# A change to a kernel

A Trainium2 kernel in Tile for eight cores. Each change is traced through the code before it is run; then its result is given, and at the end why.

## The inputs

From the reference program:

~~~python
D_MODEL = 1024
BATCH = 1
SEQ = 256
DEPTH = 2
HEAD_DIM = 64
ATT_WIDTH = D_MODEL // 2
ATT_HEADS = ATT_WIDTH // HEAD_DIM
SG_WIDTH = D_MODEL // 4
SG_GROUPS = 4
SG_GROUP_DIM = SG_WIDTH // SG_GROUPS
CONV_WIDTH = D_MODEL // 4
MIX_WIDTH = ATT_WIDTH + SG_WIDTH + CONV_WIDTH
Q_OFF = 0
K_OFF = Q_OFF + ATT_WIDTH
V_OFF = K_OFF + ATT_WIDTH
SGU_OFF = V_OFF + ATT_WIDTH
SGV_OFF = SGU_OFF + SG_WIDTH
CA_OFF = SGV_OFF + SG_WIDTH
CG_OFF = CA_OFF + CONV_WIDTH
IN_COLS = CG_OFF + CONV_WIDTH
MOBA_BLOCK = 256
MOBA_TOPK = 3
Q_CHUNK = 128
SG_CHUNK = 128
CONV_TAPS = 31
ROPE_THETA = 10000.0
N_EXPERTS = 16
N_EXPERT_GROUPS = 4
EXPERTS_PER_GROUP = N_EXPERTS // N_EXPERT_GROUPS
TOP_K = 2
D_EXPERT = D_MODEL // 2
LN_EPS = 1e-5
NEG = -1e30
DEEPNORM_ALPHA = (2.0 * DEPTH) ** 0.25
DEEPNORM_BETA = (8.0 * DEPTH) ** -0.25
kernel_name = "hymba_moba_gmlp_conformer_grouped_moe"
_drawn_inputs = setup_float32
def setup_float32(seed: int = 0) -> dict:
    key = jax.random.key(0)
    ks = jax.random.split(key, 24)
    f32 = jnp.float32
    nrm = lambda k, shape, sc: jax.random.normal(k, shape, f32) * sc
    gain = lambda k, shape: 1.0 + 0.02 * jax.random.normal(k, shape, f32)
    return {
        "x": jax.random.normal(ks[0], (BATCH, SEQ, D_MODEL), f32),
        "ln_in_g": gain(ks[1], (D_MODEL,)),
        "ln_in_b": nrm(ks[2], (D_MODEL,), 0.02),
        "w_in": nrm(ks[3], (DEPTH, D_MODEL, IN_COLS), D_MODEL ** -0.5),
        "w_out": nrm(ks[4], (DEPTH, MIX_WIDTH, D_MODEL), MIX_WIDTH ** -0.5 * DEEPNORM_BETA),
        "sg_ln_g": gain(ks[5], (DEPTH, SG_WIDTH)),
        "sg_ln_b": nrm(ks[6], (DEPTH, SG_WIDTH), 0.02),
        "sg_w": nrm(ks[7], (DEPTH, SG_GROUPS, SG_CHUNK, SG_CHUNK), SG_CHUNK ** -0.5),
        "sg_b": gain(ks[8], (DEPTH, SG_GROUPS, SG_CHUNK)),
        "conv_w": nrm(ks[9], (DEPTH, CONV_TAPS, CONV_WIDTH), CONV_TAPS ** -0.5),
        "conv_b": nrm(ks[10], (DEPTH, CONV_WIDTH), 0.02),
        "conv_ln_g": gain(ks[11], (DEPTH, CONV_WIDTH)),
        "conv_ln_b": nrm(ks[12], (DEPTH, CONV_WIDTH), 0.02),
        "ln_mix_g": gain(ks[13], (DEPTH, D_MODEL)),
        "ln_mix_b": nrm(ks[14], (DEPTH, D_MODEL), 0.02),
        "w_router": nrm(ks[15], (D_MODEL, N_EXPERTS), D_MODEL ** -0.5),
        "router_bias": nrm(ks[16], (N_EXPERTS,), 0.01),
        "w_gate": nrm(ks[17], (DEPTH, N_EXPERTS, D_MODEL, D_EXPERT), D_MODEL ** -0.5),
        "w_up": nrm(ks[18], (DEPTH, N_EXPERTS, D_MODEL, D_EXPERT), D_MODEL ** -0.5),
        "w_down": nrm(ks[19], (DEPTH, N_EXPERTS, D_EXPERT, D_MODEL), D_EXPERT ** -0.5 * DEEPNORM_BETA),
        "ln_ffn_g": gain(ks[20], (DEPTH, D_MODEL)),
        "ln_ffn_b": nrm(ks[21], (DEPTH, D_MODEL), 0.02),
    }
def setup_float32(seed=0):
    import zlib
    import numpy as np
    out = dict(_drawn_inputs(seed))
    spreads = {}
    factors = {'sg_ln_g': 14.596,
     'sg_ln_b': 17.202,
     'sg_b': 4.627,
     'conv_b': 3.012,
     'conv_ln_g': 4.413,
     'conv_ln_b': 8.0}
    for name, (base, spread) in spreads.items():
        noise = np.random.default_rng([zlib.crc32(name.encode()), seed]).standard_normal(out[name].shape)
        drawn = base * np.exp(spread * noise) if base else spread * noise
        out[name] = __import__('jax').numpy.asarray(drawn.astype(out[name].dtype))
    for name, factor in factors.items():
        out[name] = (out[name] * factor).astype(out[name].dtype)
    return out
def setup_inputs():
    return {k: jnp.asarray(v).astype(jnp.bfloat16) for k, v in setup_float32(0).items()}
~~~

## The kernel

This version passes the check below. Parts that the changes do not touch are left out, as marked.

~~~python
import numpy as np
import ml_dtypes
from concourse import mybir
import concourse.bass as bass
BF = mybir.dt.bfloat16
F32 = mybir.dt.float32
I32 = mybir.dt.int32
ALU = mybir.AluOpType
ACTF = mybir.ActivationFunctionType
AX = mybir.AxisListType
GROUPS = [list(range(8))]
ALL = ("core_a", "core_b", "hbm")
ALPHA = float((2.0 * 2) ** 0.25)
# ... lines 14 to 24 left out
def _consts():
    bf = ml_dtypes.bfloat16
    ident = np.eye(128, dtype=np.float32)
# ... lines 28 to 32 left out
    cb = np.concatenate([ident, ones / 1024.0, ones / 256.0, ones, cmask, tri, iota], axis=1).astype(bf)
# ... lines 34 to 39 left out
    rope = np.concatenate(
        [np.concatenate([c64 * 0.125, c64], 0), np.concatenate([s64 * 0.125, s64], 0)], axis=1
    ).astype(np.float32)
    pid, t, hf, c, r, p = np.ogrid[:8, :32, :2, :2, :4, :16]
    m = (c == pid // 4) & (32 * r + 16 * hf + p <= 32 * (pid % 4) + t)
    return cb, rope, m.reshape(256, 256).astype(np.float32).astype(bf)
def kernel(tc, ins, outs):
# ... lines 47 to 51 left out
    pid = nc.partition_id()
    with (
        tc.sbuf_pool(name="cst", bufs=1) as cp,
        tc.sbuf_pool(name="wts", bufs=1) as wp,
        tc.sbuf_pool(name="act", bufs=1) as ap,
        tc.sbuf_pool(name="tmp", bufs=1) as tp,
        tc.psum_pool(name="ps", bufs=8) as pp,
        tc.manual_schedule(engines={mybir.EngineType.Activation, mybir.EngineType.PE, mybir.EngineType.DVE, mybir.EngineType.Pool}),
    ):
        V, S, G, T = nc.vector, nc.scalar, nc.gpsimd, nc.tensor
        def ps(shape, dt=F32):
            return pp.tile(shape, dt, name="ps", tag="ps")
        DEP = mybir.DependencyInfo(mybir.DependencyClass.Sync, mybir.DependencyReason.DATA)
        def load(out, in_, after=None):
            d = nc.sync.dma_start(out=out, in_=in_)
# ... lines 67 to 73 stand in the diff
        ident, o1024, o256, ones, cmask, tri, iota = (cb[:, i * 128 : (i + 1) * 128] for i in range(7))
        pa0 = cp.tile([16, 128], BF, name="pa0")
        load(pa0[0:8, :], ins["ln_in_g"][:].rearrange("(r c) -> r c", c=128))
        load(pa0[8:16, :], ins["ln_in_b"][:].rearrange("(r c) -> r c", c=128))
        pb = cp.tile([124, 128], BF, name="pb")
        locs = {}
        def load_loc(l, parts, after=None):
            if l not in locs:
                locs[l] = wp.tile([128, 8, 1024], BF, name=f"loc{l}", tag="loc")
            w = ins["w_in"][l].rearrange("(k p) c -> p k c", p=128)
            for i in parts:
                load(locs[l][:, :, i * 256 : (i + 1) * 256], w[:, :, 1536 + i * 256 : 1792 + i * 256], after)
        def load_qkv(l, after=None):
            w = ins["w_in"][l].rearrange("(k p) c -> p k c", p=128)
            qk = wp.tile([128, 8, 2, 64], BF, name=f"qk{l}", tag="qk")
            load(qk[:, :, 0, :], w[:, :, bass.ds(pid * 64, 64)], after)
            load(qk[:, :, 1, :], w[:, :, bass.ds(pid * 64 + 512, 64)], after)
            qs = wp.tile([128, 8, 2, 64], BF, name=f"qs{l}", tag="qs")
            v = wp.tile([128, 8, 2, 64], BF, name=f"wv{l}", tag="wv")
            load(v[:, :, 0, :], w[:, :, bass.ds(pid * 64 + 1024, 64)], after)
# ... lines 94 to 100 left out
        def load_out(l, parts, after=None):
            if l not in wos:
                wos[l] = wp.tile([128, 8, 1024], BF, name=f"wo{l}", tag="wo")
            w = ins["w_out"][l].rearrange("(k p) c -> p k c", p=128)
# ... lines 105 to 119 stand in the diff
        paC = cp.tile([64, 128], BF, name="paC")
        rw = cp.tile([1, 272], BF, name="rw")
        wr_b = cp.tile([128, 8, 16], BF, name="wr_b")
        sgw = ap.tile([32, 2, 4, 128], BF, name="sgw", tag="fr1")
        tril = cp.tile([32, 256], BF, name="tril")
        rope = cp.tile([128, 2, 256], F32, name="rope")
        off = {}
        r = 0
        for n in ("sg_ln_g", "sg_ln_b", "conv_ln_g", "conv_ln_b", "conv_b", "ln_mix_g", "ln_mix_b", "ln_ffn_g", "ln_ffn_b"):
            off[n] = r
            r += 16 if n.startswith("ln") else 4
        nrow = r
        def load_rows(names, tr):
            for n in names:
                m = 16 if n.startswith("ln") else 4
                o = off[n]
                t_, o = (paA, o) if o < 20 else (paC, o - 20)
                dst = t_[o : o + m, :]
# ... lines 138 to 145 left out
        def bcast(apx, n):
            return apx.unsqueeze(1).to_broadcast([128, n, apx.shape[-1]])
        class Norm:
# ... lines 149 to 158 left out
            def sums(self):
                self.st = ps([128, 64])
                for k in range(self.n):
                    T.matmul(self.st[:], self.o, self.zz[:, k].rearrange("p a t -> p (a t)"), start=(k == 0), stop=(k == self.n - 1))
            def rstd(self):
                self.var = tp.tile([128, 32], F32, name=f"var{self.nm}")
                S.activation(self.var[:], self.st[:, 0:32], ACTF.Square)
                V.tensor_tensor(self.var[:], self.st[:, 32:64], self.var[:], op=ALU.subtract)
                S.activation(self.var[:], self.var[:], ACTF.Ln, bias=epst[:, self.eps : self.eps + 1])
                S.activation(self.var[:], self.var[:], ACTF.Exp, scale=-0.5)
            def center(self):
                self.d = tp.tile([128, self.n, 32], F32, name=f"d{self.nm}")
                V.tensor_tensor(self.d[:], self.z, bcast(self.st[:, 0:32], self.n), op=ALU.subtract)
                V.tensor_tensor(self.d[:], self.d[:], self.g, op=ALU.mult)
            def scale(self):
# ... lines 174 to 187 stand in the diff
        def diag_pool(dg, l, h, begin, end):
            for j in range(begin, end, 4):
                m = min(4, end - j)
                G.tensor_tensor(
                    dg[:, h, j : j + m, :],
                    ident.unsqueeze(1).to_broadcast([128, m, 128]),
                    taps(l, h)[:, j : j + m].unsqueeze(2).to_broadcast([128, m, 128]),
                    op=ALU.mult,
                )
        def diag_dve(dg, l, h, begin):
# ... lines 198 to 203 stand in the diff
            T.transpose(tx[:, k, :], x_sb[:, k * 128 : (k + 1) * 128], ident[0:32, 0:32])
        h_own = ap.tile([128, 8, 32], F32, name="h_own0", tag="h_own")
        hb = ap.tile([128, 8, 32], BF, name="hb0", tag="hb")
        xz = ap.tile([128, 8, 32], F32, name="xz", tag="z")
        V.tensor_copy(xz[:], tx[:])
        ln = Norm(xz[:], 8, o1024, (pT0[:, 0:8], pT0[:, 8:16]), "8")
        ln.squares()
        t = ps([128, 16], BF)
        T.transpose(t[:], pa0[:], ident[0:16, 0:16])
        V.tensor_copy(pT0[:], t[:])
# ... lines 214 to 219 stand in the diff
        ln.center()
        ln.scale()
        gate = ln.shift(hb[:])
        ln.shift(h_own[:])
        S.preload_act_table_set("exp_and_others")
        pT = cp.tile([128, 84], F32, name="pT")
        wrg = cp.tile([128, 2, 8, 16], F32, name="wrg")
        gwb = cp.tile([32, 4, 16], F32, name="gwb")
        rbias = cp.tile([32, 16], F32, name="rbias")
        wsT = cp.tile([128, 2, 4, 2, 32], BF, name="wsT")
        nident = cp.tile([32, 32], F32, name="nident")
        def prm(name, l, n=8):
            return pT[:, off[name] + n * l : off[name] + n * l + n]
        def prepare_rows(pa, o, n):
# ... lines 234 to 256 stand in the diff
        def prepare_router():
            wrx = tp.tile([128, 8, 16], F32, name="wrx")
            for l in range(2):
                V.tensor_tensor(wrg[:, l], wr_b[:], prm("ln_mix_g", l).unsqueeze(2).to_broadcast([128, 8, 16]), op=ALU.mult)
                V.tensor_tensor(wrx[:], wr_b[:], prm("ln_mix_b", l).unsqueeze(2).to_broadcast([128, 8, 16]), op=ALU.mult)
                V.tensor_reduce(wsum[:, l, :], wrg[:, l].rearrange("p k e -> p e k"), axis=AX.X, op=ALU.add)
                V.tensor_reduce(wsum[:, 2 + l, :], wrx[:].rearrange("p k e -> p e k"), axis=AX.X, op=ALU.add)
        def router_rows():
            t = ps([32, 80])
# ... lines 266 to 283 stand in the diff
            S.activation(hl[:, :, 0, :], h_own[:], ACTF.Copy)
            V.tensor_tensor(hl[:, :, 1, :], h_own[:], hb[:], op=ALU.subtract)
            if l == 0:
                G.memset(gr[:, 0], 0.0)
                diag_pool(diag, 0, 0, 8, 24)
                diag_dve(diag, 0, 1, 15)
            def own_cols(base, n):
                p = ps([128, n, 2, 32])
                for m in range(n):
                    for k in range(8):
                        T.matmul(p[:, m].rearrange("p a t -> p (a t)"), loc[:, k, base + m * 128 : base + (m + 1) * 128], hl[:, k].rearrange("p a t -> p (a t)"), start=(k == 0), stop=(k == 7))
                return p
            def join(nm, p, n):
                o = ap.tile([128, n, 32], F32, name=nm, tag=nm)
                V.tensor_copy(o[:], p[:, :, 1, :])
                V.tensor_tensor(o[:], o[:], p[:, :, 0, :], op=ALU.add)
                return o
            def gelu_poly(o, x):
                V.tensor_scalar(o[:], o[:], 0.044715, 1.0, op0=ALU.mult, op1=ALU.add)
# ... lines 303 to 308 stand in the diff
            vv = join("vv", pvv, 2)
# ... lines 310 to 326 stand in the diff
            G.tensor_copy(gw[:, :, :, 32:64], gs_[:])
            if l == 0:
                diag_pool(diag, 0, 1, 0, 15)
                G.memset(onef[:], 1.0)
                G.tensor_scalar(nident[:], ident[0:32, 0:32], -1.0, None, op0=ALU.mult)
                prepare_mixer()
                arrange_qkv(qkv, V.tensor_copy)
# ... lines 334 to 343 stand in the diff
            lnv.squares()
            if l == 0:
# ... lines 346 to 352 stand in the diff
            V.tensor_tensor(kT[:], rt[64:128, 0, :], rt[64:128, 1, :], op=ALU.add)
# ... lines 354 to 361 stand in the diff
            V.tensor_copy(gw[:, :, :, 0:32], gr[:, bass.ds(pid, 1)].rearrange("p o a b t -> p (o a) b t"))
            lnv.center()
            lnv.scale()
            sc = ps([128, 384])
            T.matmul(sc[:, 0:128], ident, cmask, start=True, stop=False)
            T.matmul(sc[:, 0:128], qT[:, 0:128], kT[:, 0:128], start=False, stop=True)
            T.matmul(sc[:, 256:384], ident, cmask, start=True, stop=False)
            T.matmul(sc[:, 256:384], qT[:, 128:256], kT[:, 128:256], start=False, stop=True)
            T.matmul(sc[:, 128:256], qT[:, 128:256], kT[:, 0:128], start=True, stop=True)
            nm = tp.tile([128, 2], F32, name="nm")
            V.tensor_reduce(nm[:, 0:1], sc[:, 0:128], axis=AX.X, op=ALU.max, negate=True)
            V.tensor_reduce(nm[:, 1:2], sc[:, 128:384], axis=AX.X, op=ALU.max, negate=True)
            vn = ap.tile([128, 2, 32], F32, name="vn", tag="vn")
            lnv.shift(vn[:])
            vhl = ap.tile([128, 2, 2, 32], BF, name="vhl", tag="vhl")
            split(vhl[:, 0], vhl[:, 1], vn[:])
            cv = ps([128, 2, 2, 32])
            def conv(h, begin=0, end=31):
                for j in range(begin, end):
                    T.matmul(cv[:, h], diag[:, h, j, :], gw[:, h, :, 2 + j : 34 + j], start=(j == 0), stop=(j == 30))
            conv(0)
# ... lines 383 to 389 stand in the diff
            vtp = ps([32, 2, 256], BF)
            for a in range(2):
# ... lines 392 to 436 stand in the diff
            lnc = Norm(zc[:], 2, o256, (prm("conv_ln_g", l, 2), prm("conv_ln_b", l, 2)), "c")
            lnc.squares()
            lnc.sums()
            if l == 0:
                puu = own_cols(0, 2)
                mixer_rows()
                diag = wp.tile([128, 2, 31, 128], BF, name="dg1", tag="dg")
                diag_pool(diag, 1, 0, 0, 31)
            uu = join("uu", puu, 2)
            gsu = ap.tile([128, 2, 32], F32, name="gsu", tag="gsu")
            V.tensor_tensor(gsu[:], uu[:], uu[:], op=ALU.mult)
            gelu_poly(gsu, uu)
            lnc.rstd()
            S.activation(gsu[:], gsu[:], ACTF.Exp, scale=-2.0 * C_GELU)
            pm = [ps([128, 32]) for _ in range(2)]
            for g in range(4):
                o = pm[g // 2][(g % 2) * 64 : (g % 2) * 64 + 64, :]
# ... lines 454 to 459 stand in the diff
            hc = ap.tile([128, 2, 32], F32, name="hc", tag="hc")
            lnc.shift(hc[:])
            V.tensor_scalar(gsu[:], gsu[:], 1.0, None, op0=ALU.add)
            V.reciprocal(gsu[:], gsu[:])
            th = ap.tile([128, 2, 32], F32, name="th", tag="th")
            S.activation(th[:], hc[:], ACTF.Exp, scale=-1.0)
            V.tensor_scalar(th[:], th[:], 1.0, None, op0=ALU.add)
            V.reciprocal(th[:], th[:])
            V.tensor_tensor(gsu[:], gsu[:], uu[:], op=ALU.mult)
            V.tensor_tensor(th[:], th[:], hc[:], op=ALU.mult)
            ysf = ap.tile([128, 2, 32], F32, name="ysf", tag="ysf")
            for h in range(2):
                V.tensor_tensor(ysf[:, h, :], pm[h][:], gsu[:, h, :], op=ALU.mult)
            split(yh[:, 2:4, 0, :], yh[:, 2:4, 1, :], th[:])
# ... lines 474 to 476 left out
            wo = wos[l]
# ... lines 478 to 488 left out
            for i in range(4):
                for d in range(8):
                    T.matmul(mx[:, d, 0, :], wo[:, i, d * 128 : (d + 1) * 128], yt[:, i, :], start=False, stop=(i == 3 and d == 7), skip_group_check=True)
# ... lines 492 to 495 left out
            V.scalar_tensor_tensor(z[:], h_own[:], ALPHA, mx[:, :, 0, :], op0=ALU.mult, op1=ALU.add)
            V.tensor_tensor(z[:], z[:], mx[:, :, 1, :], op=ALU.add)
            h_mid = ap.tile([128, 8, 32], F32, name="h_mid", tag="h_mid")
            hmb = ap.tile([128, 8, 32], BF, name="hmb", tag="hb")
            ln = Norm(z[:], 8, o1024, (prm("ln_mix_g", l), prm("ln_mix_b", l)), "8")
            ln.squares()
            ln.sums()
# ... lines 503 to 536 stand in the diff
            V.tensor_tensor(pr6[:, :, 0:2], b4[:, :, 0:2], b4[:, :, 2:4], op=ALU.add)
            V.tensor_tensor(pr6[:, :, 2:4], b22[:, :, :, 0], b22[:, :, :, 1], op=ALU.add)
            V.tensor_tensor(pr6[:, :, 4:5], b4[:, :, 0:1], b4[:, :, 3:4], op=ALU.add)
            V.tensor_tensor(pr6[:, :, 5:6], b4[:, :, 1:2], b4[:, :, 2:3], op=ALU.add)
            gs = tp.tile([32, 4], F32, name="gs")
            V.tensor_reduce(gs[:], pr6[:], axis=AX.X, op=ALU.max)
            gm = tp.tile([32, 1], F32, name="gm")
            V.tensor_reduce(gm[:], gs[:], axis=AX.X, op=ALU.max)
            pen = tp.tile([32, 4], F32, name="pen")
            V.tensor_scalar(pen[:], gs[:], gm[:], -1e9, op0=ALU.is_lt, op1=ALU.mult)
            mb = tp.tile([32, 16], F32, name="mb")
            V.tensor_tensor(mb[:].rearrange("p (g e) -> p g e", e=4), b4, pen[:].unsqueeze(2).to_broadcast([32, 4, 4]), op=ALU.add)
            m8 = tp.tile([32, 8], F32, name="m8")
# ... lines 550 to 569 stand in the diff
            V.tensor_copy(gsel[:], gall)
            pp_ = ps([128, 2, 2])
            T.matmul(pp_[:].rearrange("p c e -> p (c e)"), tri, mk[:].rearrange("p c e -> p (c e)"), start=True, stop=False, skip_group_check=True)
            T.matmul(pp_[:, 1, :], ones, mk[:, 0, :], start=False, stop=True, skip_group_check=True)
            pos = tp.tile([128, 4], F32, name="pos")
            V.scalar_tensor_tensor(pos[:], pp_[:].rearrange("p c e -> p (c e)"), 1.0, mk[:].rearrange("p c e -> p (c e)"), op0=ALU.add, op1=ALU.mult)
            pcnt = ps([1, 2])
            T.matmul(pcnt[:], ones[:, 0:1], mk[:, 0, :], start=True, stop=False)
            T.matmul(pcnt[:], ones[:, 0:1], mk[:, 1, :], start=False, stop=True)
            cnt = tp.tile([1, 1], I32, name="cnt")
            def gather(p):
                ps_ = pos
                if p:
                    ps_ = tp.tile([128, 4], F32, name="posp")
                    V.tensor_scalar(ps_[:], pos[:], -64.0 * p, None, op0=ALU.add)
                Sl = ap.tile([128, 2, 2, 64], BF, name="Sl", tag=f"Sl{min(p, 1)}")
                V.tensor_tensor(
                    Sl[:].rearrange("p c e s -> p (c e) s"),
                    iota[:, 0:64].unsqueeze(1).to_broadcast([128, 4, 64]),
                    ps_[:].unsqueeze(2).to_broadcast([128, 4, 64]),
# ... lines 590 to 594 left out
                for hf in range(2):
                    pX = ps([128, 4, 128])
                    for k in range(4):
                        for c in range(2):
                            T.matmul(pX[:, k, :], Ht[:, c, (hf * 4 + k) * 128 : (hf * 4 + k + 1) * 128], Sl[:, c].rearrange("p e s -> p (e s)"), start=(c == 0), stop=(c == 1))
                    if hf == 0:
                        V.tensor_copy(X[:, 0:4, :], pX[:])
# ... lines 602 to 608 stand in the diff
                    Sl, X = first if p == 0 else gather(p)
                    acts = ap.tile([128, 2, 4, 64], BF, name="acts", tag="acts")
                    Sg = ap.tile([128, 2, 2, 64], BF, name="Sg", tag="Sg")
                    V.tensor_tensor(
                        Sg[:].rearrange("p c e s -> p (c e) s"),
                        Sl[:].rearrange("p c e s -> p (c e) s"),
                        gsel[:].rearrange("p c e -> p (c e)").unsqueeze(2).to_broadcast([128, 4, 64]),
                        op=ALU.mult,
                    )
                    for e in range(2):
                        pg, pu = (ps([128, 4, 64]) for _ in range(2))
                        for q_, w_ in ((pg, moe[(l, "g", e)]), (pu, moe[(l, "u", e)])):
                            for m in range(4):
                                for k in range(8):
                                    T.matmul(q_[:, m, :], w_[:, k, m * 128 : (m + 1) * 128], X[:, k, e * 64 : (e + 1) * 64], start=(k == 0), stop=(k == 7))
                        tt = tp.tile([128, 4, 64], F32, name="tt")
                        S.activation(tt[:], pg[:], ACTF.Tanh, scale=0.5)
                        V.scalar_tensor_tensor(tt[:], tt[:], 1.0, pg[:], op0=ALU.add, op1=ALU.mult)
                        V.tensor_tensor(acts[:, e], tt[:], pu[:], op=ALU.mult)
                    if p == npass - 1:
                        S.preload_act_table_set("natural_log_exp_and_others")
                    SgT = ap.tile([128, 256], BF, name="SgT", tag="SgT")
                    pst = ps([128, 2, 128], BF)
                    for c in range(2):
# ... lines 633 to 647 stand in the diff
                        for i in range(2):
                            dd = j * 2 + i
# ... lines 650 to 659 stand in the diff
            with tc.If(nmax <= 64) as few:
                experts(1, first)
            with few.Else():
                with tc.If(nmax <= 128) as some:
# ... lines 664 to 701 stand in the diff
~~~

## The check

Each version is built for the chip and then run in the instruction-level simulator with its race detector on. The run must end, and the outputs must be finite and agree with the reference within bounds. A version can fail by a data race, a semaphore race, a deadlock, NaN or inf, wrong values, a read of memory that it has not written, or a refusal by the build. The simulator fills memory that was never written with NaN and refuses most reads of bytes that still belong to an earlier tile. Tile gives a tile its slot at its first write; tiles of one tag take their slots in the order in which the code first writes them, while other ready work may be reordered; a deadlock over slots is found when the kernel is built. The race detector takes semaphore waits and drains, with what follows from them, as order. Queue order serves between TensorE's matmuls and transposes, except in the row-tile case below; on another engine it does not order a compute instruction's write after an earlier compute instruction's read, whatever the distance. It also counts as data races, when nothing orders them, two engines on one PSUM bank and 32-partition quadrant, reads included; two matmuls from different row tiles of one tiling mode into one bank and quadrant; and two Pool instructions in which different Q7 cores both read or both write the same 16 partitions, the cores being counted from each operand's start partition. A wait on an engine's compute instruction covers its earlier compute instructions. Most reads of SBUF or PSUM bytes last written under another tensor's name are refused, padding included.

## Change 1, to the kernel above

~~~diff
--- before.py
+++ after.py
@@ -67,7 +67,7 @@
             if after is not None:
                 tc.add_manual_dep(d.ins, after.ins.name, DEP, reason="load behind send")
             return d
-        x_sb = ap.tile([32, 1024], BF, name="x_sb", tag="ot")
+        x_sb = ap.tile([32, 1024], BF, name="x_sb", tag="htm")
         load(x_sb[:], ins["x"][0])
         cb = cp.tile([128, 896], BF, name="cb")
         load(cb[:], cb_d[:, :])
@@ -105,15 +105,16 @@
             for i in parts:
                 load(wos[l][:, 2 * i : 2 * i + 2, :], w[:, 2 * i : 2 * i + 2, :], after)
         moe = {}
-        def load_exp(l, nm, e, after=None):
+        def load_exp(l, nm, e, after=None, parts=(0, 1)):
             key = {"g": "w_gate", "u": "w_up", "d": "w_down"}[nm]
             shp = [128, 4, 1024] if nm == "d" else [128, 8, 512]
-            w = wp.tile(shp, BF, name=f"w{nm}{l}{e}", tag=f"wd{e}" if nm == "d" else f"w{nm}{l}{e}")
+            if (l, nm, e) not in moe:
+                moe[(l, nm, e)] = wp.tile(shp, BF, name=f"w{nm}{l}{e}", tag=f"wd{e}" if nm == "d" else f"w{nm}{l}{e}")
+            w = moe[(l, nm, e)]
             src = ins[key][l, e].rearrange("(k p) f -> p k f", p=128)
             n = shp[1] // 2
-            for i in range(2):
+            for i in parts:
                 load(w[:, i * n : (i + 1) * n, :], src[:, i * n : (i + 1) * n, :], after)
-            moe[(l, nm, e)] = w
         load(pb[:], ins["conv_w"][:, :, :].flatten().rearrange("(r c) -> r c", c=128))
         load_loc(0, (2, 3, 1))
         paA = cp.tile([20, 128], BF, name="paA")
@@ -174,14 +175,25 @@
                 return V.tensor_tensor(self.d[:], self.d[:], bcast(self.var[:], self.n), op=ALU.mult)
             def shift(self, out, eng=None):
                 return (eng or V).tensor_tensor(out, self.d[:], self.b, op=ALU.add)
+        def open_coll(stream, dst):
+            ctx = tc.collective(replica_groups=GROUPS, shared_outs=[dst[:]], sems=1, stream=stream)
+            return ctx, ctx.__enter__(), dst
+        def send(opened, dst_ap, src_ap, **kw):
+            ctx, cc, dst = opened
+            inc = cc.remote_dma_broadcast_einops(dst_ap, src_ap, remote_sem=cc.sems[0], **kw)
+            cc.wait_inc(cc.sems[0], inc, acquire=[dst[:]])
+            last = cc.last_trigger
+            ctx.__exit__(None, None, None)
+            return last
         def coll(stream, dst, dst_ap, src_ap, **kw):
-            with tc.collective(replica_groups=GROUPS, shared_outs=[dst[:]], sems=1, stream=stream) as cc:
-                inc = cc.remote_dma_broadcast_einops(dst_ap, src_ap, remote_sem=cc.sems[0], **kw)
-                cc.wait_inc(cc.sems[0], inc, acquire=[dst[:]])
-                return cc.last_trigger
+            return send(open_coll(stream, dst), dst_ap, src_ap, **kw)
+        def warm(n):
+            w = ps([128, 512])
+            for _ in range(n):
+                T.matmul(w[:], ident, cb[:, 0:512], start=True, stop=True)
         def split(dst_hi, dst_lo, src):
             V.tensor_copy(dst_hi, src)
-            V.tensor_tensor(dst_lo, src, dst_hi, op=ALU.subtract)
+            return V.tensor_tensor(dst_lo, src, dst_hi, op=ALU.subtract)
         cwT = cp.tile([128, 124], F32, name="cwT")
         def taps(l, h):
             return cwT[:, l * 62 : (l + 1) * 62].rearrange("p (j h) -> p h j", h=2)[:, h]
@@ -198,6 +210,10 @@
             for j in range(begin, 31):
                 V.tensor_scalar(dg[:, h, j, :], ident, taps(l, h)[:, j : j + 1], None, op0=ALU.mult)
         diag = wp.tile([128, 2, 31, 128], BF, name="dg0", tag="dg")
+        Hp = cp.tile([128, 8, 8, 32], BF, name="Hp")
+        opened = open_coll("Hp", Hp)
+        pidw = cp.tile([1, 1], BF, name="pidw")
+        V.tensor_copy(pidw[:], cb[0:1, bass.ds(pid, 1)])
         pT0 = cp.tile([128, 16], F32, name="pT0")
         tx = ps([128, 8, 32], BF)
         for k in range(8):
@@ -214,6 +230,7 @@
         t = ps([128, 124], BF)
         T.transpose(t[:], pb[:], ident[0:124, 0:124])
         ln.sums()
+        warm(6)
         V.tensor_scalar(cwT[:], t[:], 0.5, None, op0=ALU.mult)
         diag_pool(diag, 0, 0, 0, 8)
         ln.rstd()
@@ -234,23 +251,24 @@
             t = ps([128, 64], BF)
             T.transpose(t[:, 0:n], pa[:], ident[0:n, 0:n])
             V.tensor_copy(pT[:, o : o + n], t[:, 0:n])
-        sgm = ap.tile([32, 8, 256], BF, name="sgm", tag="fs")
+        sgm = [ap.tile([32, 4, 256], BF, name=f"sgm{l}", tag=f"fs{l}") for l in range(2)]
         def prepare_mixer():
             sgv = sgw[:].rearrange("t l g (r h p) -> t (l g) h r p", h=2, p=16)
             for h in range(2):
                 for c in range(2):
                     o = h * 128 + c * 64
-                    G.tensor_tensor(
-                        sgm[:, :, o : o + 64].rearrange("t a (r p) -> t a r p", p=16),
-                        sgv[:, :, h],
-                        tril[:, o : o + 64].rearrange("t (r p) -> t r p", p=16).unsqueeze(1).to_broadcast([32, 8, 4, 16]),
-                        op=ALU.mult,
-                    )
+                    for l in range(2):
+                        G.tensor_tensor(
+                            sgm[l][:, :, o : o + 64].rearrange("t a (r p) -> t a r p", p=16),
+                            sgv[:, 4 * l : 4 * l + 4, h],
+                            tril[:, o : o + 64].rearrange("t (r p) -> t r p", p=16).unsqueeze(1).to_broadcast([32, 4, 4, 16]),
+                            op=ALU.mult,
+                        )
         def mixer_rows():
             t = ps([128, 16, 32], BF)
             for a in range(8):
                 for h in range(2):
-                    T.transpose(t[:, a * 2 + h, :], sgm[:, a, h * 128 : (h + 1) * 128], ident[0:32, 0:32])
+                    T.transpose(t[:, a * 2 + h, :], sgm[a // 4][:, a % 4, h * 128 : (h + 1) * 128], ident[0:32, 0:32])
             S.activation(wsT[:], t[:].rearrange("p (l g h) t -> p l g h t", l=2, g=4), ACTF.Copy)
         wsum = cp.tile([128, 4, 16], F32, name="wsum")
         onef = cp.tile([128, 32], F32, name="onef")
@@ -266,18 +284,17 @@
             T.matmul(t[:, 0:64], onef[:], wsum[:].rearrange("p a e -> p (a e)"), start=True, stop=True)
             T.matmul(t[:, 64:80], ones[0:1, 0:32], rw[:, 0:16], start=True, stop=True)
             V.tensor_copy(gwb[:].rearrange("p a e -> p (a e)"), t[:, 0:64])
-            V.tensor_scalar(rbias[:], t[:, 64:80], 0.5, None, op0=ALU.add)
-        Hp = cp.tile([128, 8, 8, 32], BF, name="Hp")
+            V.tensor_copy(rbias[:], t[:, 64:80])
         gr = cp.tile([128, 9, 2, 2, 32], BF, name="gr")
-        def gather_h(hb):
-            return coll("Hp", Hp, Hp[:].rearrange("p r k t -> p r (k t)"), hb[:].rearrange("p k t -> p (k t)"), repeat="R p f -> S p R f")
+        def gather_h(opened, hb):
+            return send(opened, Hp[:].rearrange("p r k t -> p r (k t)"), hb[:].rearrange("p k t -> p (k t)"), repeat="R p f -> S p R f")
         for l in range(2):
-            gather_h(hb)
+            gather_h(opened, hb)
             if l == 0:
                 qkv = load_qkv(0, gate)
                 load(rope[:], rope_d[:, :].rearrange("p (a t) -> p a t", a=2), gate)
             else:
-                load_out(1, (1,), gate)
+                load_out(1, (3,), gate)
             qk, qs, wv = qkv
             loc = locs[l]
             hl = ap.tile([128, 8, 2, 32], BF, name="hl", tag="hl")
@@ -303,6 +320,8 @@
                 V.tensor_tensor(o[:], o[:], x[:], op=ALU.mult)
             pga = own_cols(512, 4)
             pvv = own_cols(256, 2)
+            if l == 1:
+                puu = own_cols(0, 2)
             ga_ = join("ga_", pga, 4)
             tg = ap.tile([128, 2, 32], F32, name="tg", tag="tg")
             S.activation(tg[:], ga_[:, 2:4, :], ACTF.Tanh, scale=0.5)
@@ -310,17 +329,16 @@
             gsv = ap.tile([128, 2, 32], F32, name="gsv", tag="gsv")
             S.activation(gsv[:], vv[:], ACTF.Square)
             glu = ap.tile([128, 2, 32], F32, name="glu", tag="glu")
-            gate = V.scalar_tensor_tensor(glu[:], tg[:], 1.0, ga_[:, 0:2, :], op0=ALU.add, op1=ALU.mult)
+            V.scalar_tensor_tensor(glu[:], tg[:], 1.0, ga_[:, 0:2, :], op0=ALU.add, op1=ALU.mult)
             gs_ = ap.tile([128, 2, 2, 32], BF, name="gs_", tag="gs_")
-            split(gs_[:, :, 0, :], gs_[:, :, 1, :], glu[:])
+            gate = split(gs_[:, :, 0, :], gs_[:, :, 1, :], glu[:])
             coll("gr", gr, gr[:, 1:9].rearrange("p r a b t -> p r (a b t)"), gs_[:].rearrange("p a b t -> p (a b t)"), repeat="R p f -> S p R f")
             if l == 0:
                 load_loc(0, (0,), gate)
                 load_out(0, (2, 3), gate)
                 load(rw[:, 16:272], ins["sg_b"][:, :, :].flatten().unsqueeze(0), gate)
             else:
-                load_exp(1, "g", 0, gate)
-                load_exp(1, "u", 0, gate)
+                load_out(1, (0, 1), gate)
             gw = ap.tile([128, 2, 2, 64], BF, name="gw", tag="gw")
             if l == 0:
                 diag_pool(diag, 0, 0, 24, 31)
@@ -334,10 +352,10 @@
             gelu_poly(gsv, vv)
             S.activation(gsv[:], gsv[:], ACTF.Tanh, scale=C_GELU)
             S.preload_act_table_set("natural_log_exp_and_others")
-            pqk = ps([128, 2, 256])
+            pqk = [ps([128, 256]) for _ in range(2)]
             for s_, w_ in ((0, qk), (1, qs)):
                 for k in range(8):
-                    T.matmul(pqk[:, s_, :], w_[:, k].rearrange("p a c -> p (a c)"), Hp[:, :, k, :], start=(k == 0), stop=(k == 7))
+                    T.matmul(pqk[s_][:], w_[:, k].rearrange("p a c -> p (a c)"), Hp[:, :, k, :], start=(k == 0), stop=(k == 7))
             gv = ap.tile([128, 2, 32], F32, name="gv", tag="gv")
             V.scalar_tensor_tensor(gv[:], gsv[:], 1.0, vv[:], op0=ALU.add, op1=ALU.mult)
             lnv = Norm(gv[:], 2, o256, (prm("sg_ln_g", l, 2), prm("sg_ln_b", l, 2)), "v", eps=1)
@@ -346,7 +364,8 @@
                 prepare_rows(paA, 0, 20)
             lnv.sums()
             rt = ap.tile([128, 2, 256], F32, name="rt", tag="rt")
-            V.tensor_tensor(rt[:], pqk[:], rope[:], op=ALU.mult)
+            for s_ in range(2):
+                V.tensor_tensor(rt[:, s_, :], pqk[s_][:], rope[:, s_, :], op=ALU.mult)
             qT = ap.tile([64, 256], BF, name="qT", tag="qT")
             kT = ap.tile([64, 256], BF, name="kT", tag="kT")
             V.tensor_tensor(qT[:], rt[0:64, 0, :], rt[0:64, 1, :], op=ALU.add)
@@ -354,8 +373,6 @@
             pv = ps([128, 256])
             for k in range(8):
                 T.matmul(pv[:], wv[:, k].rearrange("p a c -> p (a c)"), Hp[:, :, k, :], start=(k == 0), stop=(k == 7))
-            if l == 1:
-                puu = own_cols(0, 2)
             lnv.rstd()
             vT = ap.tile([128, 256], BF, name="vT", tag="vT")
             S.activation(vT[:], pv[:], ACTF.Copy)
@@ -383,7 +400,7 @@
             P = ap.tile([128, 384], BF, name="P", tag="P")
             sm = tp.tile([128, 2], F32, name="sm")
             S.activation(P[:, 0:128], sc[:, 0:128], ACTF.Exp, bias=nm[:, 0:1], accum_out=sm[:, 0:1])
-            gate = S.activation(P[:, 128:384], sc[:, 128:384], ACTF.Exp, bias=nm[:, 1:2], accum_out=sm[:, 1:2])
+            S.activation(P[:, 128:384], sc[:, 128:384], ACTF.Exp, bias=nm[:, 1:2], accum_out=sm[:, 1:2])
             pvt = ps([128, 2, 128], BF)
             for a in range(2):
                 T.transpose(pvt[:, a, :], vT[:, a * 128 : (a + 1) * 128], ident)
@@ -392,45 +409,46 @@
                 for h in range(2):
                     T.transpose(vtp[:, a, h * 128 : (h + 1) * 128], vhl[:, a, h, :], ident)
             vh = ap.tile([32, 2, 256], BF, name="vh", tag="vh")
-            V.tensor_copy(vh[:], vtp[:])
+            gate = V.tensor_copy(vh[:], vtp[:])
             va = ap.tile([128, 2, 2, 256], BF, name="va", tag="fr0")
             coll("va", va, va[:].rearrange("p h a c -> p h (a c)"), vh[:].rearrange("p a c -> p (a c)"), repeat="R (h p) f -> S (R p) h f", sizes={"h": 2, "p": 16})
             vd = ap.tile([128, 2, 128], BF, name="vd", tag="vd")
             S.activation(vd[:], pvt[:], ACTF.Copy)
             if l == 0:
                 load_out(0, (0,), gate)
-                load(wr_b[:], ins["w_router"][:, :].rearrange("(k p) e -> p k e", p=128), gate)
+            else:
+                load_exp(1, "g", 0, gate, (0,))
             rc = tp.tile([128, 2], F32, name="rc")
             V.reciprocal(rc[:], sm[:])
             V.tensor_scalar(P[:, 0:128], P[:, 0:128], rc[:, 0:1], None, op0=ALU.mult)
             V.tensor_scalar(P[:, 128:384], P[:, 128:384], rc[:, 1:2], None, op0=ALU.mult)
-            conv(1, 0, 16)
+            conv(1)
             ptp = ps([128, 384], BF)
             for i in range(3):
                 T.transpose(ptp[:, i * 128 : (i + 1) * 128], P[:, i * 128 : (i + 1) * 128], ident)
-            conv(1, 16, 31)
             PT = ap.tile([128, 384], BF, name="PT", tag="PT")
-            gate = V.tensor_copy(PT[:], ptp[:])
+            V.tensor_copy(PT[:], ptp[:])
             yp = ps([128, 256])
             T.matmul(yp[:, 0:128], vd[:, 0, :], PT[:, 0:128], start=True, stop=True)
             T.matmul(yp[:, 128:256], vd[:, 0, :], PT[:, 128:256], start=True, stop=False)
             T.matmul(yp[:, 128:256], vd[:, 1, :], PT[:, 256:384], start=False, stop=True)
             ya = ap.tile([128, 8, 32], BF, name="ya", tag="ya")
-            S.activation(ya[:].rearrange("p s t -> p (s t)"), yp[:], ACTF.Copy)
+            gate = S.activation(ya[:].rearrange("p s t -> p (s t)"), yp[:], ACTF.Copy)
             yr = ap.tile([128, 8, 32], BF, name="yr", tag="yr")
             coll("yr", yr, yr[:], ya[:], rearrange="R p S f -> S p R f")
             if l == 0:
                 load_out(0, (1,), gate)
+                load(wr_b[:], ins["w_router"][:, :].rearrange("(k p) e -> p k e", p=128), gate)
                 load_rows(("ln_mix_g", "ln_mix_b", "ln_ffn_g", "ln_ffn_b"), gate)
                 load(rw[:, 0:16], ins["router_bias"][:].unsqueeze(0), gate)
                 for e in range(2):
                     load_exp(0, "g", e, gate)
                     load_exp(0, "u", e, gate)
             else:
+                load_exp(1, "g", 0, gate, (1,))
+                load_exp(1, "u", 0, gate)
                 load_exp(1, "g", 1, gate)
                 load_exp(1, "u", 1, gate)
-                load_exp(1, "d", 0, gate)
-                load_exp(1, "d", 1, gate)
             zc = ap.tile([128, 2, 32], F32, name="zc", tag="zc")
             V.tensor_tensor(zc[:], cv[:, :, 0, :], prm("conv_b", l, 2).unsqueeze(2).to_broadcast([128, 2, 32]), op=ALU.add)
             V.tensor_tensor(zc[:], cv[:, :, 1, :], zc[:], op=ALU.add)
@@ -454,6 +472,7 @@
                 T.matmul(o, ones[0:1, 0:64], rw[:, 16 + l * 128 + g * 32 : 48 + l * 128 + g * 32], start=True, stop=False)
                 for i in range(4):
                     T.matmul(o, va[:, i // 2, i % 2, g * 64 : (g + 1) * 64], wsT[:, l, g, i // 2, :], start=False, stop=(i == 3))
+            warm(5)
             yh = ap.tile([128, 4, 2, 32], BF, name="yh", tag="yh")
             lnc.center()
             lnc.scale()
@@ -503,34 +522,40 @@
             pr = ps([32, 16])
             for k in range(8):
                 T.matmul(pr[:], z[:, k, :], wrg[:, l, k, :], start=(k == 0), stop=(k == 7))
-            ln.rstd()
-            S.preload_act_table_set("exp_and_others")
-            ln.center()
             junk = tp.tile([32, 32], F32, name="junk")
             mt = tp.tile([32, 2], F32, name="mt")
+            lg = tp.tile([32, 16], F32, name="lg")
+            ln.rstd()
             V.scalar_tensor_tensor(junk[:], ln.st[0:32, 0:32], 1.0, ident[0:32, 0:32], op0=ALU.mult, op1=ALU.mult, accum_out=mt[:, 0:1])
-            lg = tp.tile([32, 16], F32, name="lg")
+            ln.center()
             V.scalar_tensor_tensor(lg[:], gwb[:, l, :], mt[:, 0:1], pr[:], op0=ALU.mult, op1=ALU.subtract)
+            V.scalar_tensor_tensor(junk[:], ln.var[0:32, :], 1.0, nident[:], op0=ALU.mult, op1=ALU.mult, accum_out=mt[:, 1:2])
+            htm = ap.tile([32, 1024], BF, name="htm", tag="htm")
+            htg = ap.tile([32, 16], BF, name="htg", tag="htg")
             def half(h):
-                a, o = slice(4 * h, 4 * h + 4), htm[:, 512 * h : 512 * h + 512]
+                a = slice(4 * h, 4 * h + 4)
                 V.tensor_tensor(ln.d[:, a], ln.d[:, a], bcast(ln.var[:], 4), op=ALU.mult)
+                yield
                 V.tensor_tensor(hmb[:, a], ln.d[:, a], ln.b[:, a], op=ALU.add)
                 t_ = ps([32, 512], BF)
                 for k in range(4):
                     T.transpose(t_[:, k * 128 : (k + 1) * 128], hmb[:, 4 * h + k, :], ident)
-                return o, t_
-            htm = ap.tile([32, 1040], BF, name="htm", tag="htm")
-            h0 = half(0)
-            V.scalar_tensor_tensor(junk[:], ln.var[0:32, :], 1.0, nident[:], op0=ALU.mult, op1=ALU.mult, accum_out=mt[:, 1:2])
-            h1 = half(1)
+                S.activation(htm[:, 512 * h : 512 * h + 512], t_[:], ACTF.Copy)
+                yield
+            h0, h1 = half(0), half(1)
+            next(h0)
             V.scalar_tensor_tensor(lg[:], lg[:], mt[:, 1:2], gwb[:, 2 + l, :], op0=ALU.mult, op1=ALU.add)
             sg = tp.tile([32, 16], F32, name="sg")
-            S.activation(sg[:], lg[:], ACTF.Tanh, scale=0.5)
             bi = tp.tile([32, 16], F32, name="bi")
-            V.scalar_tensor_tensor(bi[:], sg[:], 0.5, rbias[:], op0=ALU.mult, op1=ALU.add)
-            for o, t_ in (h0, h1):
-                S.activation(o, t_[:], ACTF.Copy)
-            V.tensor_scalar(sg[:], sg[:], 0.5, 0.5, op0=ALU.mult, op1=ALU.add)
+            S.activation(sg[:], lg[:], ACTF.Exp, scale=-1.0)
+            next(h0)
+            V.tensor_scalar(sg[:], sg[:], 1.0, None, op0=ALU.add)
+            next(h1)
+            V.reciprocal(sg[:], sg[:])
+            next(h1)
+            warm(8)
+            S.preload_act_table_set("exp_and_others")
+            V.tensor_tensor(bi[:], sg[:], rbias[:], op=ALU.add)
             b4 = bi[:].rearrange("p (g e) -> p g e", e=4)
             pr6 = tp.tile([32, 4, 6], F32, name="pr6")
             b22 = bi[:].rearrange("p (g a b) -> p g a b", a=2, b=2)
@@ -550,20 +575,22 @@
             V.max(out=m8[:], in_=mb[:])
             ga = tp.tile([32, 16], F32, name="ga")
             gsum = tp.tile([32, 1], F32, name="gsum")
-            gate = V.scalar_tensor_tensor(ga[:], mb[:], m8[:, 1:2], sg[:], op0=ALU.is_ge, op1=ALU.mult, accum_out=gsum[:])
+            V.scalar_tensor_tensor(ga[:], mb[:], m8[:, 1:2], sg[:], op0=ALU.is_ge, op1=ALU.mult, accum_out=gsum[:])
             V.reciprocal(gsum[:], gsum[:])
-            V.tensor_scalar(htm[:, 1024:1040], ga[:], gsum[:], 0.5, op0=ALU.mult, op1=ALU.mult)
-            Ht = ap.tile([128, 2, 1040], BF, name="Ht", tag="Ht")
+            gate = V.tensor_scalar(htg[:], ga[:], gsum[:], 0.5, op0=ALU.mult, op1=ALU.mult)
+            Ht = ap.tile([128, 2, 1024], BF, name="Ht", tag="Ht")
+            Hg = ap.tile([128, 2, 16], BF, name="Hg", tag="Hg")
             coll("Ht", Ht, Ht[:], htm[:], repeat="R (h p) f -> S (R p) h f", sizes={"h": 2, "p": 16})
-            if l == 0:
-                load_exp(0, "d", 0, gate)
-                load_exp(0, "d", 1, gate)
+            coll("Hg", Hg, Hg[:], htg[:], repeat="R (h p) f -> S (R p) h f", sizes={"h": 2, "p": 16})
+            load_exp(l, "d", 0, gate)
+            load_exp(l, "d", 1, gate)
+            if l == 0:
                 load_loc(1, (2, 3, 1), gate)
                 qkv = load_qkv(1, gate)
             ln.shift(h_mid[:])
             if l == 0:
                 diag_pool(diag, 1, 1, 0, 31)
-            gall = Ht[:, :, bass.ds(pid * 2 + 1024, 2)]
+            gall = Hg[:, :, bass.ds(pid * 2, 2)]
             mk = tp.tile([128, 2, 2], BF, name="mk")
             V.tensor_scalar(mk[:], gall, 0.0, None, op0=ALU.not_equal)
             gsel = tp.tile([128, 2, 2], F32, name="gsel")
@@ -602,7 +629,7 @@
                     else:
                         S.activation(X[:, 4:8, :], pX[:], ACTF.Copy)
                 return Sl, X
-            fs = ap.tile([128, 8, 8, 32], BF, name="fs", tag="fs")
+            fs = [ap.tile([128, 8, 4, 32], BF, name=f"fs{h}", tag=f"fs{h}") for h in range(2)]
             def experts(npass, first):
                 po = [None] * 4
                 for p in range(npass):
@@ -633,15 +660,16 @@
                         T.transpose(pst[:, c, :], Sg[:, c].rearrange("p e s -> p (e s)"), ident)
                     V.tensor_copy(SgT[:].rearrange("p (r c q) -> p c r q", c=2, q=16), pst[:].rearrange("p c (r q) -> p c r q", q=16))
                     Y = ap.tile([128, 1024], BF, name="Y", tag="rt")
-                    for n in range(2):
-                        pY = ps([128, 512])
+                    for n in range(4):
+                        pY = ps([128, 256])
                         for m in range(4):
                             for e in range(2):
-                                T.matmul(pY[e * 64 : (e + 1) * 64, :], acts[:, e, m, :], moe[(l, "d", e)][:, m, n * 512 : (n + 1) * 512], start=(m == 0), stop=(m == 3))
-                        if n == 0:
-                            V.tensor_copy(Y[:, 0:512], pY[:])
+                                T.matmul(pY[e * 64 : (e + 1) * 64, :], acts[:, e, m, :], moe[(l, "d", e)][:, m, n * 256 : (n + 1) * 256], start=(m == 0), stop=(m == 3))
+                        o = Y[:, n * 256 : (n + 1) * 256]
+                        if n % 2 == 0:
+                            V.tensor_copy(o, pY[:])
                         else:
-                            S.activation(Y[:, 512:1024], pY[:], ACTF.Copy)
+                            S.activation(o, pY[:], ACTF.Copy)
                     for j in range(4):
                         if p == 0:
                             po[j] = ps([128, 2, 256])
@@ -650,10 +678,11 @@
                             T.matmul(po[j][:, i, :], Y[:, dd * 128 : (dd + 1) * 128], SgT[:], start=(p == 0 and i == 0), stop=(p == npass - 1 and i == 1), skip_group_check=True)
                 for j in range(4):
                     src = po[j][:].rearrange("p d (s t) -> p s d t", s=8)
+                    o = fs[j // 2][:, :, 2 * (j % 2) : 2 * (j % 2) + 2, :]
                     if j % 2 == 0:
-                        V.tensor_copy(fs[:, :, 2 * j : 2 * j + 2, :], src)
+                        V.tensor_copy(o, src)
                     else:
-                        S.activation(fs[:, :, 2 * j : 2 * j + 2, :], src, ACTF.Copy)
+                        S.activation(o, src, ACTF.Copy)
             first = gather(0)
             ET = mybir.EngineType
             nmax = nc.values_load(cnt[0:1, 0:1], engines=(ET.PE, ET.Activation, ET.DVE), min_val=0, max_val=256)
@@ -664,38 +693,47 @@
                     experts(2, first)
                 with some.Else():
                     experts(4, first)
-            fr = ap.tile([128, 8, 256], BF, name="fr", tag="fr0")
-            tr = coll("fr", fr, fr[:], fs[:].rearrange("p s k t -> p s (k t)"), rearrange="R p S f -> S p R f")
-            if l == 0:
+            warm(8)
+            fr = []
+            for h in range(2):
+                fr.append(ap.tile([128, 8, 128], BF, name=f"fr{h}", tag=f"fr{h}"))
+                tr = coll(f"fr{h}", fr[h], fr[h][:], fs[h][:].rearrange("p s k t -> p s (k t)"), rearrange="R p S f -> S p R f")
+            if l == 0:
+                opened = open_coll("Hp", Hp)
                 load_loc(1, (0,), tr)
-                load_out(1, (2, 3, 0), tr)
+                load_out(1, (2,), tr)
                 arrange_qkv(qkv, G.tensor_copy)
-            pf = ps([128, 8, 32])
-            for r_ in range(8):
-                T.matmul(pf[:].rearrange("p k t -> p (k t)"), ident, fr[:, r_, :], start=(r_ == 0), stop=(r_ == 7))
             z2 = ap.tile([128, 8, 32], F32, name="z2", tag="z")
-            V.scalar_tensor_tensor(z2[:], h_mid[:], ALPHA, pf[:], op0=ALU.mult, op1=ALU.add)
+            for h in range(2):
+                pf = ps([128, 4, 32])
+                for r_ in range(8):
+                    T.matmul(pf[:].rearrange("p k t -> p (k t)"), ident, fr[h][:, r_, :], start=(r_ == 0), stop=(r_ == 7))
+                V.scalar_tensor_tensor(z2[:, 4 * h : 4 * h + 4], h_mid[:, 4 * h : 4 * h + 4], ALPHA, pf[:], op0=ALU.mult, op1=ALU.add)
             h_own = ap.tile([128, 8, 32], F32, name="h_own", tag="h_own")
             hb = ap.tile([128, 8, 32], BF, name="hb", tag="hb")
             ln = Norm(z2[:], 8, o1024, (prm("ln_ffn_g", l), prm("ln_ffn_b", l)), "8")
             ln.squares()
             ln.sums()
+            warm(6)
             ln.rstd()
-            S.preload_act_table_set("exp_and_others")
             ln.center()
-            gate = ln.scale()
-            ln.shift(hb[:])
-            if l == 0:
+            if l == 0:
+                S.preload_act_table_set("exp_and_others")
+                ln.scale()
+                gate = ln.shift(hb[:])
                 ln.shift(h_own[:])
-        ot = ap.tile([32, 1024], BF, name="ot", tag="ot")
-        for hf in range(2):
+        for h in range(2):
+            a = slice(4 * h, 4 * h + 4)
+            V.tensor_tensor(ln.d[:, a], ln.d[:, a], bcast(ln.var[:], 4), op=ALU.mult)
+            V.tensor_tensor(hb[:, a], ln.d[:, a], ln.b[:, a], op=ALU.add)
             pt = ps([32, 512], BF)
             for k in range(4):
-                T.transpose(pt[:, k * 128 : (k + 1) * 128], hb[:, hf * 4 + k, :], ident)
-            if hf == 0:
-                V.tensor_copy(ot[:, 0:512], pt[:])
+                T.transpose(pt[:, k * 128 : (k + 1) * 128], hb[:, h * 4 + k, :], ident)
+            ot = ap.tile([32, 512], BF, name=f"ot{h}", tag=f"ot{h}")
+            if h == 0:
+                S.activation(ot[:], pt[:], ACTF.Copy)
             else:
-                S.activation(ot[:, 512:1024], pt[:], ACTF.Copy)
-        og = wp.tile([32, 8, 1024], BF, name="og", tag="wo")
-        coll("og", og, og[:], ot[:], repeat="R p f -> S p R f")
-        nc.sync.dma_start(out=outs[0][0].rearrange("(r p) d -> p r d", p=32), in_=og[:])
+                V.tensor_copy(ot[:], pt[:])
+            og = wp.tile([32, 8, 512], BF, name=f"og{h}", tag=("wo", "loc")[h])
+            coll(f"og{h}", og, og[:], ot[:], repeat="R p f -> S p R f")
+            nc.sync.dma_start(out=outs[0][0][:, h * 512 : (h + 1) * 512].rearrange("(r p) d -> p r d", p=32), in_=og[:])
~~~

### Trace

1. Hunks in order.
- `x_sb` moves from tag "ot" to "htm". `load_exp` gains `parts` and creates its tile once.
- `coll` splits into `open_coll` and `send`. `warm(n)` is new: a PSUM tile "ps", never read. `split` returns its second op.
- `Hp` is created and opened in the preamble, and `pidw` is written. `warm(6)` is added there.
- `sgm` becomes two tiles, tags fs0 and fs1. `rbias` loses +0.5. `gather_h` takes the opened collective.
- Layer 1: `puu` moves up. `pqk` becomes two banks. Weight loads and gates are redistributed. `conv(1)` becomes whole. `wr_b` is loaded later.
- `warm(5)` is added. The router uses Exp and reciprocal, and `half` becomes a generator.
- `htm`/`Ht` lose 16 columns to `htg`/`Hg` (stream "Hg"), and the "d" loads move there for both layers.
- `fs`, `fr`, `pf`, `ot`, `og` are halved; `pY` is quartered; more `warm` calls are added. `og0` takes tag "wo", `og1` takes "loc".

2. Tags and sizes. `x_sb` [32,1024] BF is 2048 B, as is the new `htm`; `x_sb` is last read by the preamble transposes. `sgm[l]` is 4·256·2 = 2048 B and `fs[h]` is 8·4·32·2 = 2048 B, so fs0 and fs1 match. `va` is 2048 B on fr0 and `fr0` is 8·128·2 = 2048 B. `sgw` is 2048 B on fr1, the same as `fr1`. `og` is 8·512·2 = 8192 B inside the 16384 B slots of "wo" and "loc". The two `ot` tiles replace one of 2048 B. The fr0 slot shrinks from 4096 B, so SBUF use falls.

3. Does any shared slot have its next tile first written before the last one is finished? `sgm` is read in `mixer_rows` at layer 0, before `experts` writes `fs`. `sgw` is read in `prepare_mixer`, before `fr1`. `wos[1]` is last read in the `mx` matmuls and `locs[1]` in the three layer 1 `own_cols` calls, all before the final loop. The old tile's accessors precede the new tile in code, so each release can be met.

4. `load_exp` in layer 1. After `va`: `("g", 0, gate, (0,))` loads k 0..3. After `yr`: `(1,)` loads k 4..7, then u0, g1 and u1 follow. "d" 0 and 1 come after `htg`. All precede `experts`. In layer 0, g and u load after `yr` and d after `htg`. The wd0 and wd1 slots are last read by the layer 0 experts, before the layer 1 "d" load. Closed.

5. `load_out(1, …)`: parts (2,) at the end of layer 0, (3,) after `Hp`, (0,1) after `gr`. That is all four pairs, 2i..2i+1 for i = 0..3, before `wo = wos[l]`. Layer 0 still has (2,3), (0,), (1,). `load_loc` is untouched.

6. `wr_b` now loads after `coll("yr")`. Its reader is `prepare_router`, whose call stands in left-out lines. Every line from the old load place to the new one is printed and contains no call to it, so moving the load cannot pass a reader there. Closed as far as the print shows.

7. The early open. `ctx.__enter__()` with `shared_outs=[Hp[:]]` offers `Hp` to the peers. Could a peer overwrite `Hp` while it is being read? In the preamble nothing reads `Hp`. In layer 1 the open stands after both `fr` sends, so the reads `Hp[:, :, k, :]` in the `pqk` and `pv` matmuls of layer 0 are earlier in code and tracked against `shared_outs`. Between open and send no other collective is opened: preamble work in one case, loads and the norm in the other. `send` runs `wait_inc` before `__exit__`, as the old `with` block did. `last_trigger` is read before the exit, as before. The local `opened` is rebound at layer 0 and used once at layer 1, so each context is sent and closed exactly once. A cycle would need `Hp`'s readiness to depend on its own send; its readers belong to the previous layer. Closed.

8. `pidw`: `V.tensor_copy(pidw[:], cb[0:1, bass.ds(pid, 1)])`. Columns 0..7 of 896 are loaded, partition 0 is used, and the bf16 addresses are element-aligned. `pidw` is never read. Legal.

9. `warm`: out [128,512] fp32 is 2048 B, exactly one bank; the Trainium skill's PSUM page limits one matmul output to a bank. Operands are `ident` and `cb[:, 0:512]`, both loaded. Each matmul has start and stop, so there is no stale accumulation. Only TensorE touches the tile, with the same 128-row operand each time, so queue order covers its repeats. A slot formerly read by another engine is waited for at first write.

10. PSUM slots, 8 of them. Engine order is code order, so in straight code a deadlock over these slots needs more than 8 tiles open at one point.
- Layer 1 near `cv`: `puu`, `pqk0`, `pqk1`, `lnv.st`, `pv`, `sc`, `cv` is at most 7, and the `pqk` pair is finished after `rt` and `pv` after `vT`.
- Later: `puu`, `cv`, `pvt`, `vtp`, then `ptp`, `yp`, each copied out soon; at most 6.
- `warm(5)`: `lnc.st`, `pm` twice, `w`; `puu` ended at `join("uu")`.
- Router: `ln.st`, `pr`, two `t_`, `w`, making 5.
- Experts, p = 0: `pY` plus `po` growing to 4. At p = 1: four `po` plus `pg`, `pu`, or plus one `pX`, `pst` or `pY`; the next tile's predecessor is always copied out by an earlier instruction. With double tiles in flight, 8 holds.
Closed.

11. `pqk[s_]`: 8 matmuls each, into separate banks, and `rt[:, s_, :]` is written by two multiplies with one PSUM input each. Shape [128,256] matches `rope[:, s_, :]`.

12. `conv(1)`: j runs 0..30, start at 0, stop at 30, into `cv[:, 1]`. Its start clears bits of the whole bank, but `cv[:, 0]` is complete and nothing accumulates there afterwards; the skill's PSUM page says the data stays. Closed.

13. `prepare_mixer`: `sgv[:, 4l:4l+4, h]` is [32,4,4,16], and output and tril operand match it. All operands start at partition 0, so Q7 core k meets its own partitions. `mixer_rows`: a = 5 reads `sgm[1][:, 1]`, that is l = 1, g = 1, as in the old index. Written in full: h and c give o = 0, 64, 128, 192.

14. Router values. Old: sigmoid by Tanh, with `rbias` carrying the 0.5. New: Exp(−lg), +1, reciprocal is the sigmoid itself, and `bi = sg + rbias` without the offset. Equal.
`lg` needs `mt[:, 0:1]`, written two DVE ops before, then `mt[:, 1:2]`, written before the second use; Tile supplies the waits. Each PSUM-reading op has a single PSUM input.
Table set: Exp runs before `preload_act_table_set("exp_and_others")`, right after the Ln and Exp of `rstd`, and Exp is in that set. Tanh in experts comes after the preload.

15. Generators. `half` has two yields; each of h0 and h1 gets two `next`, so no StopIteration, and the whole body runs. h0 scales, then shifts, transposes and copies to columns 0..511; h1 does 512..1023. `center` precedes both, and `ln.d` is scaled before its shift. `ln.shift(h_mid[:])` comes later, when both halves are scaled. Closed.

16. `htg` [32,16] gets gates through `tensor_scalar`. `Hg` uses the same pattern as `Ht`, so row (R p), h agree. `gall = Hg[:, :, bass.ds(pid * 2, 2)]` spans at most 14..15 of 16. `gather` reads `Ht` up to column 1024, the new width.

17. `pY`: n = 0..3, columns n·256, into halves of partitions; n = 3 covers 768..1023. The two e groups start on different quadrants, so their clears do not meet. `fs[j // 2]`: j = 3 writes `fs[1]` k 2..3, i.e. dd 6, 7. `pf` sums `fr[h][:, r_, :]` over r 0..7, and `z2` halves cover k 0..7.

18. Tail. Layer 1 leaves `ln.d` centred and unscaled; the final loop scales each half by `ln.var`, adds `ln.b[:, a]`, writes `hb[:, a]` and transposes exactly k = 4h..4h+3. In layer 0 `scale` runs in full. No double scaling. `ot{h}` and `og{h}` are [.., 512], and the output columns h·512 join up. `h_own` of layer 1 is neither written nor read.

19. Weighing. No fault is met. The riskiest new access is a peer's write into `Hp` after the early open in layer 1; it closes on `opened = open_coll("Hp", Hp)` standing behind every layer 0 read and naming `Hp[:]` in `shared_outs`. The residue is how the builder treats a collective held open across other work. A pass is forecast.

Verdict before the run: it passes the check (chance of passing: 79 in 100).

### Result

The version passed the check.

## Why change 1 passed

A near version deadlocked:

~~~text
concourse.bass_interp.DeadlockException: Deadlock detected!
Tile rt_378 (needed by I-379, InstTensorTensor from kernel.py::367) is waiting for a slot of tag 'rt' (without tag= or offset=, a tile's tag is its name) of pool 'act' (bufs=1); all of that tag's slots are held by sgm_216.
If the tiles on a line above must be live at the same time, raise bufs= for their tag or give some of them another tag.
Core 0, ins I-380, InstTensorTensor from kernel.py::367 deadlocked waiting for instruction I-379, InstTensorTensor from kernel.py::367 to start in instruction I-380
[cut]
~~~

From that version to this one:

~~~diff
--- before.py
+++ after.py
@@ -252,5 +252,5 @@
             T.transpose(t[:, 0:n], pa[:], ident[0:n, 0:n])
             V.tensor_copy(pT[:, o : o + n], t[:, 0:n])
-        sgm = ap.tile([32, 8, 256], BF, name="sgm", tag="rt")
+        sgm = [ap.tile([32, 4, 256], BF, name=f"sgm{l}", tag=f"fs{l}") for l in range(2)]
         def prepare_mixer():
             sgv = sgw[:].rearrange("t l g (r h p) -> t (l g) h r p", h=2, p=16)
@@ -258,15 +258,16 @@
                 for c in range(2):
                     o = h * 128 + c * 64
-                    G.tensor_tensor(
-                        sgm[:, :, o : o + 64].rearrange("t a (r p) -> t a r p", p=16),
-                        sgv[:, :, h],
-                        tril[:, o : o + 64].rearrange("t (r p) -> t r p", p=16).unsqueeze(1).to_broadcast([32, 8, 4, 16]),
-                        op=ALU.mult,
-                    )
+                    for l in range(2):
+                        G.tensor_tensor(
+                            sgm[l][:, :, o : o + 64].rearrange("t a (r p) -> t a r p", p=16),
+                            sgv[:, 4 * l : 4 * l + 4, h],
+                            tril[:, o : o + 64].rearrange("t (r p) -> t r p", p=16).unsqueeze(1).to_broadcast([32, 4, 4, 16]),
+                            op=ALU.mult,
+                        )
         def mixer_rows():
             t = ps([128, 16, 32], BF)
             for a in range(8):
                 for h in range(2):
-                    T.transpose(t[:, a * 2 + h, :], sgm[:, a, h * 128 : (h + 1) * 128], ident[0:32, 0:32])
+                    T.transpose(t[:, a * 2 + h, :], sgm[a // 4][:, a % 4, h * 128 : (h + 1) * 128], ident[0:32, 0:32])
             S.activation(wsT[:], t[:].rearrange("p (l g h) t -> p l g h t", l=2, g=4), ACTF.Copy)
         wsum = cp.tile([128, 4, 16], F32, name="wsum")
~~~

The place that could most easily break is the slot lent to `sgm`. It is filled by `prepare_mixer()` in layer 0 and last read by the `T.transpose` lines of `mixer_rows()`, which are called only after `lnc.sums()`. No tile of the same tag may need its first write before that.

In the near version `sgm` had `tag="rt"`. The message says `rt_378`, needed by I-379, waits for the one slot of tag `rt`, held by `sgm_216`, and I-380, on the same source line, waits for I-379 to start. That first write fits `V.tensor_tensor(rt[:, s_, :], pqk[s_][:], rope[:, s_, :], op=ALU.mult)`. The slot is freed by the `mixer_rows()` transposes, which stand in TensorE order behind the `sc` matmuls. Those read `qT` and `kT`, made from `rt`. The message names the slot, its holder and the waiting instructions I-379 and I-380; the rest of this cycle follows from the code (likely).

The passing line is `tag=f"fs{l}"`. The next tiles of those tags, `fs0` and `fs1`, are first written at the end of `experts`, after `mixer_rows()` and with nothing it needs behind them. The rule, from the check's text and the message: a tile gets its slot at first write, and `bufs=1` lends one slot per tag.

On a chip. No chip run of this version is shown, and a pass in the simulator leaves that open.

The trace in hindsight. The forecast was right. Step 3 decided it: `sgm` is read in `mixer_rows` before `experts` writes `fs`, the order that `tag="rt"` lacked. The last step ranked the early `Hp` open as riskiest; the pass settles its doubt about a collective held open, for the simulator.

Step 1: "`pY` is quartered" is false; the tile goes from `[128, 512]` to `[128, 256]`, half, while the loop goes from 2 trips to 4. Step 1 also says the "d" loads "move there for both layers"; layer 0's already stood there, and only layer 1's moved.

Step 14: "written two DVE ops before" is false. `ln.center()` issues two ops between, so `mt[:, 0:1]` is written three ops before the first use in `lg`.

Step 6 rests partly on left-out lines.

To carry over. When a tile is moved to another tag of a `bufs=1` pool, find the old tile's last reader and check that nothing it waits for, through in-order engine queues, needs the tag's next tile.
